# A change to a kernel

A Trainium2 kernel in Tile. Each change is traced through the code before it is run; then its result is given, and at the end why.

## The inputs

From the reference program:

~~~python
D_MODEL = 2048
BATCH = 1
SEQ = 256
DEPTH = 2
HEAD_DIM = 128
MIX_WIDTH = D_MODEL
ATTN_HEADS = (MIX_WIDTH // 2) // HEAD_DIM
ATTN_WIDTH = ATTN_HEADS * HEAD_DIM
GMLP_WIDTH = MIX_WIDTH - ATTN_WIDTH
GMLP_GROUPS = 8
GMLP_GROUP_DIM = GMLP_WIDTH // GMLP_GROUPS
CHUNK = 128
DILATED_BRANCHES = ((128, 1), (512, 4), (2048, 16))
ROPE_THETA = 10000.0
D_FF = 4 * D_MODEL
NORM_EPS = 1e-6
LN_EPS = 1e-5
IN_WIDTH = 3 * ATTN_WIDTH + 2 * GMLP_WIDTH
kernel_name = "hybrid_dilated_attn_gmlp_trunk"
_drawn_inputs = setup_inputs
def setup_inputs(seed: int = 0) -> dict:
    key = jax.random.key(seed)
    ks = jax.random.split(key, 13)
    f32 = jnp.float32
    nrm = lambda k, shape, s: jax.random.normal(k, shape, f32) * s
    return {
        "x": nrm(ks[0], (BATCH, SEQ, D_MODEL), 1.0),
        "norm1_g": 1.0 + nrm(ks[1], (DEPTH, D_MODEL), 0.02),
        "w_in": nrm(ks[2], (DEPTH, D_MODEL, IN_WIDTH), D_MODEL ** -0.5),
        "gmlp_ln_g": 1.0 + nrm(ks[3], (DEPTH, GMLP_GROUPS, GMLP_GROUP_DIM), 0.02),
        "gmlp_ln_b": nrm(ks[4], (DEPTH, GMLP_GROUPS, GMLP_GROUP_DIM), 0.02),
        "w_spatial": nrm(ks[5], (DEPTH, GMLP_GROUPS, CHUNK, CHUNK), CHUNK ** -0.5),
        "b_spatial": 1.0 + nrm(ks[6], (DEPTH, GMLP_GROUPS, CHUNK), 0.1),
        "w_out": nrm(ks[7], (DEPTH, MIX_WIDTH, D_MODEL), MIX_WIDTH ** -0.5),
        "norm2_g": 1.0 + nrm(ks[8], (DEPTH, D_MODEL), 0.02),
        "w_up": nrm(ks[9], (DEPTH, D_MODEL, D_FF), D_MODEL ** -0.5),
        "w_down": nrm(ks[10], (DEPTH, D_FF, D_MODEL), D_FF ** -0.5),
        "final_g": 1.0 + nrm(ks[11], (D_MODEL,), 0.02),
    }
def setup_inputs(seed=0):
    import zlib
    import numpy as np
    out = dict(_drawn_inputs(seed))
    spreads = {}
    factors = {'norm1_g': 3.218, 'gmlp_ln_g': 7.991, 'gmlp_ln_b': 8.0, 'final_g': 8.41, 'norm2_g': 8.0}
    for name, (base, spread) in spreads.items():
        noise = np.random.default_rng([zlib.crc32(name.encode()), seed]).standard_normal(out[name].shape)
        drawn = base * np.exp(spread * noise) if base else spread * noise
        out[name] = __import__('jax').numpy.asarray(drawn.astype(out[name].dtype))
    for name, factor in factors.items():
        out[name] = (out[name] * factor).astype(out[name].dtype)
    return out
~~~

## The kernel

This version passes the check below.

~~~python
import math
from contextlib import ExitStack
import concourse.bass as bass
import concourse.tile as tile
from concourse import mybir
from concourse._compat import with_exitstack
F32 = mybir.dt.float32
F32R = mybir.dt.float32r
I32 = mybir.dt.int32
AF = mybir.ActivationFunctionType
OP = mybir.AluOpType
AX = mybir.AxisListType
P = 128
D = 2048
S = 256
DEPTH = 2
KC = D // P
NH = 8
AW = NH * P
INW = 5 * AW
DFF = 4 * D
NORM_EPS = 1e-6
LN_EPS = 1e-5
SCALE = P ** -0.5
GC0 = math.sqrt(2.0 / math.pi)
GC1 = GC0 * 0.044715
MAGIC = float(0x5F3759DF)
BRANCHES = ((128, 1), (512, 4), (2048, 16))
NEG = -1.0e30
RAW_BUFS = 7
HI_BUFS = 6
LO_BUFS = 6
FRONT = ("cosR", "nr", "rv2", "rt2", "nhalf", "mx", "den")
BUDGET = 1.2
ORDER = {1: ((7, 10), (13, 14)), 6: ((12, 15), (2, 3), (7, 8)), 7: ((7, 10), (2, 3)), 8: ()}
FINAL = (7, 7, 6)
LAST = (4, 6, 8, 10, 0, 2, 12, 14)
USUAL = ((7, 9), (2, 3), (13, 14))
WARM = 11
HALVES = 5
BEHIND, BETWEEN = 3, 2
D_SCORES, D_NORM, D_TURN, D_VALUES = 2, 1, 3, 2
def constants():
    import numpy as np
    half = P // 2
    inv = (10000.0 ** (-np.arange(half, dtype=np.float64) / half)).astype(np.float32)
    ang = (np.arange(S, dtype=np.float32)[:, None] * inv[None, :]).astype(np.float64)
    cos, sin = np.cos(ang).T, np.sin(ang).T
    cos = np.concatenate([cos, cos], 0)
    sin = np.concatenate([-sin, sin], 0)
    d = P + np.arange(P)[:, None] - np.arange(2 * P)[None, :]
    n = np.zeros(d.shape)
    for window, dilation in BRANCHES:
        n += (d >= 0) & (d <= window) & (d % dilation == 0)
    mask = np.where(n > 0, np.log(np.maximum(n, 1)), NEG)
    tri = np.triu(np.ones((P, P)))
    return np.concatenate([cos, sin, mask, tri, np.eye(P)], 1).astype(np.float32)
@with_exitstack
def trunk(ctx: ExitStack, tc: tile.TileContext, layout, xT, consts, gains, w, b_sp, w_sp, out):
    nc = tc.nc
    ctx.enter_context(tc.manual_schedule())
    cp = ctx.enter_context(tc.tile_pool(name="cp", bufs=1))
    wp = ctx.enter_context(tc.tile_pool(name="wp", bufs=1))
    fp = ctx.enter_context(tc.tile_pool(name="fp", bufs=1))
    hp = ctx.enter_context(tc.tile_pool(name="hp", bufs=1))
    tp = ctx.enter_context(tc.tile_pool(name="tp", bufs=1))
    dp = ctx.enter_context(tc.tile_pool(name="dp", bufs=1, space=bass.MemoryType.DRAM))
    pacc = ctx.enter_context(tc.tile_pool(name="pacc", bufs=1, space=bass.MemoryType.PSUM))
    paux = ctx.enter_context(tc.tile_pool(name="paux", bufs=4, space=bass.MemoryType.PSUM))
    vec, act, pe = nc.vector, nc.scalar, nc.tensor
    ARENA = {}
    for tag, size, copies in (("spb", 1024, 1), ("wsp", 1024, 1), ("vt", 2048, 1), ("k", 512, 2), ("tmpA", 1024, 1),
                              ("q", 512, 1), ("p1", 512, 1), ("p0", 256, 1), ("pt", 384, 2), ("tmpB", 1024, 1)):
        ARENA[tag] = [sum(a[1] * a[2] for a in ARENA.values()), size, copies, 0]
    FIRST = 4096
    shared = [None]
    ar = tp.tile([P, sum(a[1] * a[2] for a in ARENA.values()) - FIRST], F32, name="ar")
    inner_flat = ar[:, 0:2048]
    inner = inner_flat.rearrange("p (k t) -> p k t", k=NH)
    stage, stage_one = ar[:, 2048:3840], ar[:, 3840:4096]
    rest_sums = ar[:, 4096:5120].rearrange("p (k t) -> p k t", k=4)
    def new_shared(dtype):
        shared[0] = tp.tile([P, FIRST], dtype, name="shared", tag="shared", bufs=1)
    def t32(name, shape, bufs=1, tag=None):
        if (tag or name) in ARENA:
            a = ARENA[tag or name]
            o = a[0] + a[3] % a[2] * a[1]
            a[3] += 1
            t = shared[0][:, o:o + math.prod(shape)] if o < FIRST else ar[:, o - FIRST:o - FIRST + math.prod(shape)]
            return t if len(shape) == 1 else t.rearrange("p (a b) -> p a b", a=shape[0])
        pool = fp if (tag or name) in FRONT else tp
        return pool.tile([P, *shape], F32, name=name, tag=tag or name, bufs=bufs)
    bank_at = [0]
    def acc_bank(i=None, of=4):
        if i is None:
            i = bank_at[0] = (bank_at[0] + 1) % of
        return pacc.tile([P, 512], F32, name=f"acc{i}", tag=f"acc{i}")
    def aux_bank():
        return paux.tile([P, 512], F32, name="aux", tag="aux")
    class Sub:
        loads, frees = True, 1
        def __init__(self, *spec):
            self.i = len(layout)
            self.kc, self.n = spec[-2:]
            layout.append(spec)
        def load(self, parts):
            self.raw = wp.tile([P, 1024], F32, name="raw", tag="raw", bufs=RAW_BUFS)
            m = 1024 // parts
            for j in range(parts):
                nc.sync.dma_start(self.raw[:, j * m:(j + 1) * m], w[self.i][:, j * m:(j + 1) * m])
        def high(self, parts, between=None):
            self.h = wp.tile([P, 1024], F32R, name="hi", tag="hi", bufs=HI_BUFS)
            self.hi = self.h.rearrange("p (k n) -> p k n", n=self.n)
            m = 1024 // parts
            for j in range(parts):
                if between and j:
                    between()
                act.activation(self.h[:, j * m:(j + 1) * m], self.raw[:, j * m:(j + 1) * m], AF.Copy)
        def low(self, parts, between=None):
            lo = wp.tile([P, 1024], F32R, name="lo", tag="lo", bufs=LO_BUFS)
            self.lo = lo.rearrange("p (k n) -> p k n", n=self.n)
            m = 1024 // parts
            for j in range(parts):
                r = slice(j * m, (j + 1) * m)
                if between and j:
                    between()
                vec.tensor_tensor(lo[:, r], self.raw[:, r], self.h[:, r].bitcast(F32), op=OP.subtract)
    class Top(Sub):
        def high(self, parts):
            h = wp.tile([P, 1024], F32R, name="hi", tag="hi", bufs=HI_BUFS)
            self.hi = h[:, 0:512].rearrange("p (k n) -> p k n", k=2)
            act.activation(self.hi, self.left(), AF.Copy)
        def low(self, parts):
            lo = wp.tile([P, 1024], F32R, name="lo", tag="lo", bufs=LO_BUFS)
            self.lo = lo[:, 0:512].rearrange("p (k n) -> p k n", k=2)
            vec.tensor_tensor(self.lo, self.left(), self.hi.bitcast(F32), op=OP.subtract)
        def left(self):
            return self.raw.rearrange("p (k n) -> p k n", k=2)[:, :, 0:256]
        def right(self):
            return self.raw.rearrange("p (k n) -> p k n", k=2)[:, :, 256:512]
        frees = 0
    class Bottom(Sub):
        left, right, frees = Top.left, Top.right, 0
    class Sums(Sub):
        loads = False
        def __init__(self, top, bottom, second):
            self.top, self.bottom, self.second = top, bottom, second
            self.n = 512
        def high(self, parts):
            t, b = self.top, self.bottom
            self.raw = (b if self.second else t).raw
            if not self.second:
                vec.tensor_tensor(t.left(), t.right(), t.left(), op=OP.subtract)
                vec.tensor_tensor(t.right(), b.right(), t.right(), op=OP.subtract)
            Sub.high(self, 1)
            if not self.second:
                vec.tensor_tensor(b.right(), b.right(), t.left(), op=OP.subtract)
                vec.tensor_tensor(b.left(), b.right(), b.left(), op=OP.subtract)
    con = cp.tile([P, 1024], F32, name="con")
    cols = cp.tile([P, (2 * DEPTH + 1) * KC + 2 * DEPTH * NH], F32, name="cols")
    g_all = cols[:, 0:(2 * DEPTH + 1) * KC].rearrange("p (a b) -> p a b", b=KC)
    lnb = cols[:, (2 * DEPTH + 1) * KC:].rearrange("p (a b c) -> p a b c", a=DEPTH, b=2)
    cos, sin = con[:, 0:256], con[:, 256:512]
    mask, tri, ident = con[:, 512:768], con[:, 768:896], con[:, 896:1024]
    ones = cp.tile([P, P], F32, name="ones")
    x = cp.tile([P, KC, S], F32, name="x")
    hs = hp.tile([P, KC, 2, S], F32R, name="hs")
    warm = cp.tile([P, 2], F32, name="warm")
    queue, due, behind = [], [], []
    now = [0]
    def later(delay, cost, fn):
        queue.append((now[0] + delay, cost, fn))
    def soon(delay, fn):
        due.append((now[0] + delay, fn))
    def run_due(calls=due):
        for item in [i for i in calls if i[0] <= now[0]]:
            calls.remove(item)
            item[1]()
    def run_queue(budget):
        while queue and queue[0][0] <= now[0] and budget > 0:
            _, cost, fn = queue.pop(0)
            budget -= cost
            fn()
    def run_until(done):
        while not done():
            queue.pop(0)[2]()
    def flush():
        for calls in (due, behind):
            while calls:
                calls.pop(0)[1]()
        run_until(lambda: not queue)
    class Norm:
        def __init__(self, g):
            self.g = g
            self.acc = []
        def chunks(self, c):
            self.chunks_high(c)
            self.chunks_low(c)
        def chunks_high(self, c, n=2):
            for j in range(c, c + n):
                act.activation(hs[:, j, 0, :], x[:, j, :], AF.Copy, scale=g_all[:, self.g, j:j + 1])
        def chunks_low(self, c, n=2):
            for j in range(c, c + n):
                vec.scalar_tensor_tensor(hs[:, j, 1, :], x[:, j, :], g_all[:, self.g, j:j + 1],
                                         hs[:, j, 0, :].bitcast(F32), op0=OP.mult, op1=OP.subtract)
        def square(self, c, alone=False):
            sq = t32("nsq", [2, S], tag="cross", bufs=2) if self.acc else t32("nacc", [2, S])
            if alone:
                for j in range(2):
                    act.activation(sq[:, j, :], x[:, c + j, :], AF.Square)
            else:
                act.activation(sq, x[:, c:c + 2, :], AF.Square)
            if not self.acc or alone:
                self.acc.append(sq)
            else:
                vec.tensor_tensor(self.acc[0], self.acc[0], sq, op=OP.add)
        def gain(self, c):
            for j in range(c, c + 2):
                act.activation(x[:, j, :], x[:, j, :], AF.Copy, scale=g_all[:, self.g, j:j + 1])
        def factor(self, root=None):
            ps = aux_bank()
            parts = [a[:, j, :] for a in self.acc for j in range(2)]
            for n, a in enumerate(parts):
                for tt in range(2):
                    pe.matmul(ps[:, tt:tt + 1], lhsT=a[:, tt * P:(tt + 1) * P], rhs=ones[:, 0:1],
                              start=(n == 0 and tt == 0), stop=(n == len(parts) - 1), skip_group_check=True)
            self.r = t32("nr", [2])
            rsqrt(vec, self.r, ps[:, 0:2], 1.0 / D, NORM_EPS, [2], root)
        def spread(self, copy=True):
            self.ps = aux_bank()
            for tt in range(2):
                pe.matmul(self.ps[:, tt * P:(tt + 1) * P], lhsT=self.r[:, tt:tt + 1].to_broadcast([P, P]), rhs=ident,
                          start=(tt == 0), stop=True, skip_group_check=True)
            if not copy:
                return
            self.R = t32("nR", [S])
            act.activation(self.R, self.ps[:, 0:S], AF.Copy)
    def rsqrt(e, y, src, scale, eps, shape, root=None):
        tag = "x".join(map(str, shape))
        v = t32("rv", shape, tag=f"rv{tag}")
        t = t32("rt", shape, tag=f"rt{tag}")
        if root is not None:
            act.activation(y, src, AF.Sqrt, bias=root, scale=scale)
        vec.tensor_scalar(v, src, scale, eps, op0=OP.mult, op1=OP.add)
        if root is not None:
            vec.reciprocal(y, y)
        else:
            vec.tensor_scalar(t.bitcast(I32), v.bitcast(I32), 1, None, op0=OP.logical_shift_right)
            e.tensor_scalar(y.bitcast(I32), t.bitcast(I32), -1.0, MAGIC, op0=OP.mult, op1=OP.add)
        for _ in range(3 if root is None else 1):
            if e is vec:
                vec.scalar_tensor_tensor(t, y, -0.5, y, op0=OP.mult, op1=OP.mult)
                vec.tensor_tensor(t, t, v, op=OP.mult)
                vec.scalar_tensor_tensor(y, t, 1.5, y, op0=OP.add, op1=OP.mult)
                continue
            e.tensor_tensor(t, y, y, op=OP.mult)
            e.tensor_tensor(t, t, v, op=OP.mult)
            e.tensor_scalar(t, t, -0.5, 1.5, op0=OP.mult, op1=OP.add)
            e.tensor_tensor(y, y, t, op=OP.mult)
    steps = []
    left_over = []
    summed, sum_parts = [True], [None]
    def sums_ready():
        run_until(lambda: summed[0])
    def collect(fn, *args, **kw):
        n = len(steps)
        fn(*args, **kw)
        part = steps[n:]
        del steps[n:]
        return part
    def transposed(name, l, row0, nk, col0, ncols, moving, after, between=None, apart=False, of=4, cols=None):
        cols = cols or range(0, ncols, 256)
        order = [(c, k) for c in cols for k in range(0, nk, 4)]
        if between:
            h = nk // 8
            order[h:2 * h], order[2 * h:3 * h] = order[2 * h:3 * h], order[h:2 * h]
        accs = {}
        for n, (c, k0) in enumerate(order):
            if between and n == nk // 4:
                mark(between)
            wt = Sub(name, l, row0 + k0 * P, col0 + c, 4, 256)
            def mm(wt=wt, k0=k0, c=c):
                two = apart and c == cols[-1]
                if k0 == 0:
                    accs[c] = [acc_bank(of=of), acc_bank(of=of)] if two else acc_bank(of=of)
                ps = accs[c]
                for cb in range(2):
                    o = ps[cb][:, 0:S] if two else ps[:, cb * S:(cb + 1) * S]
                    for k in range(4):
                        xs = moving(k0 + k)
                        hi, lo = (t[:, k, cb * P:(cb + 1) * P] for t in (wt.hi, wt.lo))
                        first, last = k0 + k == 0 and (two or cb == 0), k0 + k == nk - 1
                        for j, (lhs, rhs) in enumerate(((hi, 0), (lo, 0), (hi, 1))):
                            if left_over and 3 * k + j == BETWEEN:
                                for call in left_over:
                                    call()
                                left_over.clear()
                            pe.matmul(o, lhsT=lhs, rhs=xs[:, rhs, :], start=(first and j == 0), stop=(last and j == 2),
                                      skip_group_check=True)
            steps.append((wt, mm, (lambda c=c: after(c, accs[c])) if k0 + 4 == nk else None))
    def fast(name, l, row0, col0, tiles, slots, fresh, last, done):
        o = []
        for p in range(2):
            top, bottom = (cls(name, l, row0 + (4 * h + 2 * p) * P, col0, 2, 512) for h, cls in enumerate((Top, Bottom)))
            upper, lower = Sums(top, bottom, False), Sums(top, bottom, True)
            def mm(p=p, top=top, bottom=bottom, upper=upper, lower=lower):
                if p == 0:
                    o.extend(slots())
                half = tiles[0][0]
                sums_ready()
                extra = sum_parts[0]
                left, right = slice(0, 256), slice(256, 512)
                calls = []
                def product(n, a, lower_rows, tt, b, cols):
                    for k in range(2):
                        xh, xl = (a[:, 4 * lower_rows + 2 * p + k, i, tt * P:(tt + 1) * P] for i in range(2))
                        hi, lo = b.hi[:, k, cols], b.lo[:, k, cols]
                        for j, (lhs, rhs) in enumerate(((xh, hi), (xh, lo), (xl, hi))):
                            calls.append(lambda k=k, j=j, lhs=lhs, rhs=rhs: pe.matmul(
                                o[n], lhsT=lhs, rhs=rhs, start=(p == 0 and k == 0 and j == 0 and n in fresh),
                                stop=(n in last and p == 1 and k == 1 and j == 2), skip_group_check=True))
                for n, args in enumerate((
                        (half, 0, 0, top, left), (half, 1, 0, bottom, left), (extra, 1, 0, bottom, right),
                        (extra, 1, 1, upper, left), (extra, 0, 1, upper, right), (extra, 0, 0, lower, right),
                        (half, 1, 1, lower, left))):
                    product(n, *args)
                for call in calls[:-BEHIND]:
                    call()
                left_over.extend(calls[-BEHIND:])
            steps.append(((top, bottom, upper, lower), mm, (lambda: done(o)) if p and done else None))
    def natural(name, l, col0, ncols, after):
        for c in range(0, ncols, 512):
            acc = [None]
            for k0 in range(0, KC, 2):
                wt = Sub(name, l, k0 * P, col0 + c, 2, 512)
                def mm(wt=wt, k0=k0, acc=acc):
                    if k0 == 0:
                        acc[0] = [acc_bank(), acc_bank()]
                    for k in range(2):
                        for tt in range(2):
                            xh = hs[:, k0 + k, 0, tt * P:(tt + 1) * P]
                            xl = hs[:, k0 + k, 1, tt * P:(tt + 1) * P]
                            hi, lo = wt.hi[:, k, :], wt.lo[:, k, :]
                            ps = acc[0][tt]
                            pe.matmul(ps, lhsT=xh, rhs=hi, start=(k0 + k == 0), stop=False)
                            pe.matmul(ps, lhsT=xh, rhs=lo, start=False, stop=False)
                            pe.matmul(ps, lhsT=xl, rhs=hi, start=False, stop=(k0 + k == KC - 1))
                steps.append((wt, mm, (lambda c=c, acc=acc: after(c, acc[0])) if k0 + 2 == KC else None))
    def mark(fn):
        steps.append((None, fn, None))
    def from_hs(k):
        return hs[:, k, :, :]
    def from_tiles(tiles, n):
        return lambda k: tiles[k // n][0][:, k % n, :, :]
    def new_half(cell):
        cell[0] = tp.tile([P, NH, 2, S], F32R, name="half", tag="half", bufs=2)
    def gelu(z, u, then):
        act.activation(u, z, AF.Square)
        def inner():
            vec.scalar_tensor_tensor(u, u, GC0 / (4 * GC1), z, op0=OP.add, op1=OP.mult)
            act.activation(u, u, AF.Tanh, scale=8 * GC1)
            soon(1, outer)
        def outer():
            then(u, z)
        soon(1, inner)
    def pair(ps):
        return ps.rearrange("p (a b) -> p a b", a=2)
    def update(norm, c, ps, final, last):
        alone = last and final and c == KC - 2
        for j in range(2) if alone else [slice(0, 2)]:
            xj = x[:, c + j, :] if alone else x[:, c:c + 2, :]
            vec.tensor_tensor(xj, xj, ps[j][:, 0:S] if alone else pair(ps)[:, j, :], op=OP.add)
        if final:
            if not last:
                norm.chunks(c)
            norm.square(c, alone)
            if last:
                norm.gain(c)
    def layer(l, n1, n2, n3, last):
        par = {}
        def start():
            if l == 0:
                nc.scalar.dma_start(con, consts)
            new_shared(F32)
            sb = t32("spb", [NH, P])
            nc.scalar.dma_start(sb, bass.AP(tensor=b_sp.tensor, offset=b_sp.offset + l * AW,
                                            ap=[[0, P], [P, NH], [1, P]]))
            ws = t32("wsp", [NH, P])
            nc.scalar.dma_start(ws, w_sp[l])
            par["spb"], par["wsp"] = sb, ws
            nc.gpsimd.tensor_tensor(ws, ws, tri[:, None, :].to_broadcast([P, NH, P]), op=OP.mult)
            par["vt"] = t32("vt", [2, AW])
            par["heads"] = par["normed"] = 0
        def shift():
            for i in range(2):
                ps = aux_bank()
                pe.matmul(ps, lhsT=ones, rhs=par["wsp"][:, 4 * i:4 * i + 4, :].rearrange("p a b -> p (a b)"),
                          start=True, stop=True)
                for g in range(4 * i, 4 * i + 4):
                    sb = par["spb"][:, g, :]
                    vec.scalar_tensor_tensor(sb, ps[:, (g - 4 * i) * P:(g - 4 * i + 1) * P], lnb[:, l, 1, g:g + 1], sb,
                                             op0=OP.mult, op1=OP.add)
        if l:
            mark(start)
        mix_a, mix_g = [None], [None]
        qk = {}
        turned = []
        def after_v(c, ps):
            if l == 0 and c == 0:
                soon(7, lambda: values_in(c, ps))
            else:
                values_in(c, ps)
        def values_in(c, ps):
            for tt in range(2):
                act.activation(par["vt"][:, tt, c:c + 512], ps[tt], AF.Copy, scale=n1.r[:, tt:tt + 1])
        def rope():
            n1.spread()
            n1.cos, n1.sin = t32("cosR", [S]), t32("sinR", [S])
            vec.tensor_tensor(n1.cos, cos, n1.ps[:, 0:S], op=OP.mult)
            vec.tensor_tensor(n1.sin, sin, n1.ps[:, 0:S], op=OP.mult)
            n1.half = t32("nhalf", [2])
            vec.tensor_scalar(n1.half, n1.r, 0.5, None, op0=OP.mult)
        def after_qk(name, j, ps):
            o = t32(name, [2, S], bufs=2 if name == "k" else 1)
            ps = pair(ps)
            sw = t32("sw", [2, S], bufs=1, tag="tmpA")
            h = P // 2
            act.activation(sw[0:h], ps[h:P], AF.Copy)
            act.activation(sw[h:P], ps[0:h], AF.Copy)
            vec.tensor_tensor(o, ps, n1.cos[:, None, :].to_broadcast([P, 2, S]), op=OP.mult)
            vec.tensor_tensor(sw, sw, n1.sin[:, None, :].to_broadcast([P, 2, S]), op=OP.mult)
            vec.tensor_tensor(o, o, sw, op=OP.add)
            qk[name] = o
            if name == "q":
                q, k = qk["q"], qk["k"]
                later(D_SCORES, 3.0, lambda: scores(j, q, k))
        def scores(j, q, k):
            if turned:
                values(*turned.pop())
            else:
                spare = aux_bank()
                for h in range(2):
                    pe.matmul(spare[:, h * P:(h + 1) * P], lhsT=ones, rhs=ident, start=(h == 0), stop=True,
                              skip_group_check=True)
            s1, s0 = aux_bank(), aux_bank()
            for h in range(2):
                pe.matmul(s1[:, h * S:(h + 1) * S], lhsT=q[:, h, P:S], rhs=k[:, h, :], start=(h == 0), stop=True,
                          skip_group_check=True)
            for h in range(2):
                pe.matmul(s0[:, h * P:(h + 1) * P], lhsT=q[:, h, 0:P], rhs=k[:, h, 0:P], start=(h == 0), stop=True,
                          skip_group_check=True)
            p1, p0 = t32("p1", [2, S], bufs=1), t32("p0", [2, P], bufs=1)
            m = t32("mx", [2, 2])
            den = t32("den", [2, 2])
            for n, (s, p, w) in enumerate(((s1, p1, S), (s0, p0, P))):
                vec.scalar_tensor_tensor(p, s[:, 0:2 * w].rearrange("p (a b) -> p a b", a=2), SCALE,
                                         mask[:, None, 2 * P - w:].to_broadcast([P, 2, w]), op0=OP.mult, op1=OP.add)
                vec.tensor_reduce(m[:, n, :], p, axis=AX.X, op=OP.max, negate=True)
                for h in range(2):
                    act.activation(p[:, h, :], p[:, h, :], AF.Exp, bias=m[:, n, h:h + 1],
                                   accum_out=den[:, n, h:h + 1])
            later(D_NORM, 1.5, lambda: normalise(j, p1, p0, den))
        def normalise(j, p1, p0, den):
            vec.reciprocal(den, den)
            for n, p in enumerate((p1, p0)):
                for h in range(2):
                    act.activation(p[:, h, :], p[:, h, :], AF.Copy, scale=den[:, n, h:h + 1])
            later(D_TURN, 0.5, lambda: turn(j, p1, p0))
        def turn(j, p1, p0):
            pts = []
            for h in range(2):
                ps = aux_bank()
                for n, src in enumerate((p0[:, h, :], p1[:, h, 0:P], p1[:, h, P:S])):
                    pe.transpose(ps[:, n * P:(n + 1) * P], src, ident)
                pt = t32("pt", [3 * P], bufs=2)
                act.activation(pt, ps[:, 0:3 * P], AF.Copy)
                pts.append(pt)
            turned.append((j, pts))
            if j == 3:
                later(D_VALUES, 1.0, lambda: values(*turned.pop()))
        def values(j, pts):
            ps = aux_bank()
            vt = par["vt"]
            for h in range(2):
                c = (2 * j + h) * P
                pe.matmul(ps[:, h * S:(h + 1) * S], lhsT=vt[:, 0, c:c + P], rhs=pts[h][:, 0:S], start=(h == 0),
                          stop=False, skip_group_check=True)
                pe.matmul(ps[:, h * S + P:(h + 1) * S], lhsT=vt[:, 1, c:c + P], rhs=pts[h][:, S:3 * P], start=False,
                          stop=True, skip_group_check=True)
            if mix_a[0] is None:
                new_half(mix_a)
            to_half(mix_a[0], 2 * j, ps.rearrange("p (a b) -> p a b", a=2))
            par["heads"] += 1
        def to_half(t, c, src, wait=False):
            act.activation(t[:, c:c + 2, 0, :], src, AF.Copy)
            def low():
                vec.tensor_tensor(t[:, c:c + 2, 1, :], src, t[:, c:c + 2, 0, :].bitcast(F32), op=OP.subtract)
            if wait:
                behind.append((now[0] + 1, low))
            else:
                low()
        def after_gv(c, ps):
            z, u = t32("gz", [2, 512], tag="tmpB"), t32("gu", [2, 512], tag="tmpA")
            for tt in range(2):
                act.activation(z[:, tt, :], ps[tt], AF.Copy, scale=n1.half[:, tt:tt + 1])
            def then(u, z):
                run_until(lambda: par["heads"] == 4)
                if c == 0:
                    par["y"] = t32("gy", [2, AW], tag="vt")
                    par["mv"] = t32("mv", [2, NH, 2])
                vec.scalar_tensor_tensor(par["y"][:, :, c:c + 512], u, 1.0, z, op0=OP.add, op1=OP.mult)
                later(1, 1.5, lambda: stats(c // P))
            gelu(z, u, then)
        def stats(g0):
            y, mv = par["y"], par["mv"]
            st = t32("bst", [2, 4, 6])
            for tt in range(2):
                for g in range(4):
                    vec.bn_stats(st[:, tt, g, :], y[:, tt, (g0 + g) * P:(g0 + g + 1) * P])
            for tt in range(2):
                for g in range(4):
                    vec.bn_aggr(mv[:, tt, g0 + g, :], st[:, tt, g, :])
            later(0, 1.0, lambda: layer_norm(g0))
        def layer_norm(g0):
            y, mv = par["y"], par["mv"]
            r = t32("lr", [2, 4])
            rsqrt(nc.gpsimd, r, mv[:, :, g0:g0 + 4, 1], 1.0, LN_EPS, [2, 4])
            for g in range(4):
                for tt in range(2):
                    yg = y[:, tt, (g0 + g) * P:(g0 + g + 1) * P]
                    nc.gpsimd.tensor_scalar(yg, yg, mv[:, tt, g0 + g, 0:1], r[:, tt, g:g + 1],
                                            op0=OP.subtract, op1=OP.mult)
            par["normed"] += 4
        def spatial(g0):
            run_until(lambda: par["normed"] > g0)
            ps = aux_bank()
            for h in range(2):
                for c in range(2):
                    pe.matmul(ps[:, (2 * h + c) * P:(2 * h + c + 1) * P],
                              lhsT=par["y"][:, c, (g0 + h) * P:(g0 + h + 1) * P],
                              rhs=par["wsp"][:, g0 + h, :], start=(h == 0 and c == 0), stop=True, skip_group_check=True)
            return ps
        def after_gu(c, ps):
            z, u = t32("uz", [2, S], tag="tmpB"), t32("ug", [2, S], tag="tmpA")
            vec.scalar_tensor_tensor(z, pair(ps), 0.5, n1.R[:, None, :].to_broadcast([P, 2, S]), op0=OP.mult, op1=OP.mult)
            def then(u, z):
                ps = spatial(c // P)
                vec.scalar_tensor_tensor(u, u, 1.0, z, op0=OP.add, op1=OP.mult)
                soon(1, lambda: gate(c // P, u, ps))
            gelu(z, u, then)
        def gate(g0, u, ps):
            sp = t32("sp", [2, S], tag="cross", bufs=2)
            for h in range(2):
                g = g0 + h
                vec.scalar_tensor_tensor(sp[:, h, :].rearrange("p (a b) -> p a b", a=2),
                                         ps[:, h * S:(h + 1) * S].rearrange("p (a b) -> p a b", a=2),
                                         lnb[:, l, 0, g:g + 1],
                                         par["spb"][:, g, None, :].to_broadcast([P, 2, P]),
                                         op0=OP.mult, op1=OP.add)
            vec.tensor_tensor(u, u, sp, op=OP.mult)
            if mix_g[0] is None:
                new_half(mix_g)
            to_half(mix_g[0], g0, u)
        base = len(steps)
        natural("w_in", l, 2 * AW, AW, after_v)
        d = 0
        if l == 0:
            d = 9
            for i in range(KC // 4):
                hook(base + 6 + i, lambda i=i: (n1.square(4 * i), n1.square(4 * i + 2)))
            hook(base + 4, start)
        hook(base + d + 3, n1.factor)
        hook(base + d + 6, rope)
        hook(base + d + 8, shift)
        for j in range(4):
            transposed("w_in", l, 0, KC, AW + j * 256, 256, from_hs, lambda c, ps, j=j: after_qk("k", j, ps))
            transposed("w_in", l, 0, KC, j * 256, 256, from_hs, lambda c, ps, j=j: after_qk("q", j, ps))
        natural("w_in", l, 4 * AW, AW, after_gv)
        transposed("w_in", l, 0, KC, 3 * AW, AW, from_hs, after_gu)
        both = from_tiles([mix_a, mix_g], NH)
        transposed("w_out", l, 0, KC, 0, D, both, lambda c, ps: update(n2, c // P, ps, True, False), between=flush)
        hid = [[None] for _ in range(8)]
        def wide(t):
            return t[:, None, :].to_broadcast([P, 2, S])
        def squared():
            n2.spread()
            n2.r2, n2.R2 = t32("nr2", [2]), t32("nR2", [S])
            act.activation(n2.r2, n2.r, AF.Square)
            act.activation(n2.R2, n2.R, AF.Square)
        def after_down(e, c, ps):
            if e == 8:
                update(n3, c, ps, True, last)
            elif c < 12:
                vec.tensor_tensor(pair(ps), pair(ps), wide(n2.R2), op=OP.mult)
                update(n3, c, ps, False, last)
            elif e == 1:
                act.activation(rest_sums[:, c - 12:c - 10, :], pair(ps), AF.Copy)
            else:
                y = rest_sums[:, c - 12:c - 10, :]
                vec.tensor_tensor(y, y, pair(ps), op=OP.add)
        def rest_in(c):
            y = rest_sums[:, c - 12:c - 10, :]
            vec.tensor_tensor(y, y, wide(n2.R2), op=OP.mult)
            vec.tensor_tensor(x[:, c:c + 2, :], x[:, c:c + 2, :], y, op=OP.add)
        def after_up(e):
            def f(c, ps):
                if hid[e][0] is None:
                    new_half(hid[e])
                z = inner[:, c // P:c // P + 2, :]
                if e < 7:
                    act.activation(z, pair(ps), AF.Relu)
                else:
                    vec.scalar_tensor_tensor(z, pair(ps), 0.0, wide(n2.R), op0=OP.max, op1=OP.mult)
                act.activation(z, z, AF.Square)
                to_half(hid[e][0], c // P, z, True)
                if c == 768:
                    summed[0] = False
                    if e == 0:
                        new_shared(F32R)
                        sum_parts[0] = shared[0].rearrange("p (k h t) -> p k h t", k=NH, h=2)
                    later(1, 1.5, sums)
            return f
        def sums():
            a11, a12, a21, a22 = (inner[:, 4 * k:4 * k + 4, t * P:(t + 1) * P] for t in range(2) for k in range(2))
            vec.tensor_tensor(a22, a21, a22, op=OP.add)
            vec.tensor_tensor(a21, a11, a21, op=OP.subtract)
            vec.tensor_tensor(a11, a22, a11, op=OP.subtract)
            vec.tensor_tensor(a12, a12, a11, op=OP.subtract)
            def parts(k):
                to_half(sum_parts[0], k, inner[:, k:k + 2, :])
                summed[0] = k == 6
            for k in range(0, 8, 2):
                later(0, 0.6, lambda k=k: parts(k))
        def combine(place, c, banks, o=None):
            d1, d2, d3, d5, d7, d6, d4 = (place[:, 256 * n:256 * (n + 1)] for n in range(7))
            p1, p2, p3, p5, p7, p6, p4 = o or (d1, d2, d3, d5, d7, d6, d4)
            if o:
                act.activation(d1, p1, AF.Copy)
            vec.tensor_tensor(d2, d1, p2, op=OP.add)
            vec.tensor_tensor(d6, d1, p6, op=OP.add)
            vec.tensor_tensor(d7, d6, p7, op=OP.add)
            vec.tensor_tensor(d6, d6, p5, op=OP.add)
            vec.tensor_tensor(d3, d6, p3, op=OP.add)
            vec.tensor_tensor(d4, d7, d4, op=OP.subtract)
            if o:
                vec.tensor_tensor(d4, d4, p4, op=OP.subtract)
            vec.tensor_tensor(d7, d7, p5, op=OP.add)
            def scale():
                for tt, out in enumerate(((d2, d3), (d4, d7))):
                    for d in out:
                        act.activation(d, d, AF.Copy, scale=n2.r2[:, tt:tt + 1])
            soon(3, scale)
            wait = 6 if o else 7
            soon(wait, lambda: turn_back(c, d2, d4, banks[0]))
            soon(wait + (1 if o else 2), lambda: turn_back(c + 2, d3, d7, banks[1]))
        def turn_back(c, first, second, bank):
            ps = bank()
            for j in range(2):
                for tt, src in enumerate((first, second)):
                    o = j * S + tt * P
                    pe.transpose(ps[:, o:o + P], src[:, j * P:(j + 1) * P], ident)
            soon(1, lambda: update(n3, c, ps, False, last))
        def halves(bank):
            return [bank[:, 0:256], bank[:, 256:512]]
        held = []
        def sevenths():
            if not held:
                held.extend(h for _ in range(4) for h in halves(aux_bank()))
            return held[6:8]
        def slots_first():
            seventh = sevenths()[1]
            return held[0:6] + [seventh]
        def slots_other(g, banks):
            seventh = sevenths()[g - 1]
            banks[:] = [acc_bank(2), acc_bank(3), acc_bank(1 - bank_at[0])]
            return [h for b in banks for h in halves(b)] + [seventh]
        far = [dp.tile([P, 256 if g == 0 else 7 * 256], F32, name=f"far{l}{g}") for g in range(3)]
        def put(e, g, r):
            src = stage[:, r] if g else stage_one
            nc.gpsimd.dma_start(far[g][:, r], src, **({} if e == max(g, 1) else {"accum_op": OP.add}))
        def seventh_out(e, o):
            act.activation(stage_one, o[6], AF.Copy)
            put(e, 0, slice(0, 256))
        def first_done(e):
            def f(o):
                if e < 7:
                    soon(5, lambda: seventh_out(e, o))
                else:
                    soon(10, lambda: nc.gpsimd.dma_start(stage[:, 1536:1792], far[0]))
                    soon(15, lambda: combine(stage, 0, [aux_bank] * 2, o))
                    for i, c in enumerate((12, 14)):
                        soon(17 + 2 * i, lambda c=c: rest_in(c))
            return f
        def other_done(e, g, banks):
            here = [lambda i=i: acc_bank(i) for i in (2, 3)]
            def rest(o):
                act.activation(stage[:, 1536:1792], o[6], AF.Copy)
                for i in range(4):
                    soon(2 * i, lambda r=slice(512 * i, min(512 * (i + 1), 1792)): move(r))
                if e == FINAL[g]:
                    soon(9, lambda: combine(stage, 4 * g, here))
            def move(r):
                if e < FINAL[g]:
                    put(e, g, r)
                else:
                    nc.gpsimd.dma_start(stage[:, r], far[g][:, r], accum_op=OP.add)
            def f(o):
                for i in (2, 0, 1):
                    act.activation(stage[:, 512 * i:512 * (i + 1)], banks[i], AF.Copy)
                soon(5, lambda: rest(o))
            return f
        base = len(steps)
        for e in range(9):
            up, down, quick = [], [], []
            if e == 8:
                mark(lambda: bank_at.__setitem__(0, 1))
            if e < 8:
                up = collect(transposed, "w_up", l, 0, KC, e * 1024, 1024, from_hs, after_up(e), of=2)
            if e:
                w = 512 * len(ORDER.get(e, USUAL))
                hidden = [hid[e - 1]]
                down = collect(transposed, "w_down", l, (e - 1) * 1024, 8, w, D - w, from_tiles(hidden, NH),
                               lambda c, ps, e=e, w=w: after_down(e, (c + w) // P, ps),
                               apart=last and e == 8, of=2 if e < 8 else 4,
                               cols=None if e < 8 else [c * P for c in LAST])
                for g, at in enumerate(ORDER.get(e, USUAL)):
                    banks = []
                    quick += zip(at, collect(fast, "w_down", l, (e - 1) * 1024, 512 * g, hidden,
                                             (lambda g=g, banks=banks: slots_other(g, banks)) if g else slots_first,
                                             (0, 2, 4, 6) if g or e == 1 else (6,), range(7) if g or e == 7 else (6,),
                                             other_done(e, g, banks) if g else first_done(e)))
            quick = dict(quick)
            for i, one in enumerate(up + down):
                if i in quick:
                    steps.append(quick[i])
                steps.append(one)
        if last:
            hook(base + 4, lambda: act.activation(warm[:, 0:1], ones[:, 0:1], AF.Sqrt))
        hook(base + 1, n2.factor)
        hook(base + 2, squared)
    hooks = {}
    def hook(i, fn):
        hooks.setdefault(i, []).append(fn)
    norms = [Norm(i) for i in range(2 * DEPTH + 1)]
    for l in range(DEPTH):
        layer(l, norms[2 * l], norms[2 * l + 1], norms[2 * l + 2], l == DEPTH - 1)
    subs = [u for wt, _, _ in steps if wt is not None for u in (wt if isinstance(wt, tuple) else (wt,))]
    n_load, n_high, n_low, n_raw = [0], [0], [0], [0]
    xv = xT.rearrange("(k p) t -> p k t", p=P)
    def load_more():
        while n_load[0] < len(subs):
            if not subs[n_load[0]].loads:
                n_load[0] += 1
                continue
            if n_raw[0] == RAW_BUFS:
                return
            c = 2 * n_load[0]
            if 0 < c < KC:
                nc.sync.dma_start(x[:, c:c + 2, :], xv[:, c:c + 2, :])
            subs[n_load[0]].load(2 if n_load[0] < HALVES else 1)
            n_load[0] += 1
            n_raw[0] += 1
    def high_to(n, parts=1):
        while n_high[0] < min(n, len(subs)):
            if not subs[n_high[0]].loads:
                low_to(n_high[0] - subs[n_high[0]].second)
            subs[n_high[0]].high(parts)
            n_high[0] += 1
    def low_to(n, parts=1):
        while n_low[0] < min(n, len(subs)):
            subs[n_low[0]].low(parts)
            n_raw[0] -= subs[n_low[0]].frees
            n_low[0] += 1
    nc.scalar.dma_start(x[:, 0:1, :], xv[:, 0:1, :])
    nc.scalar.dma_start(cols, gains)
    nc.scalar.dma_start(x[:, 1:2, :], xv[:, 1:2, :])
    vec.memset(ones, 1.0)
    vec.memset(warm[:, 1:2], NORM_EPS)
    act.activation(warm[:, 0:1], ones[:, 0:1], AF.Tanh)
    spare = aux_bank()
    for _ in range(WARM):
        pe.matmul(spare[:, 0:P], lhsT=ones, rhs=ones, start=True, stop=True)
    load_more()
    for i in range(2):
        one = i == 0
        subs[i].high(2, lambda: norms[0].chunks_high(2 * i, 2 - one))
        subs[i].low(2, lambda: norms[0].chunks_low(2 * i, 2 - one))
        if one:
            norms[0].chunks_high(1, 1)
            norms[0].chunks_low(1, 1)
    n_high[0] = n_low[0] = 2
    n_raw[0] -= 2
    done = 0
    for n, (wt, mm, after) in enumerate(steps):
        now[0] = done
        if wt is None:
            mm()
        else:
            ahead = min(2 + max(done - 10, 0) // 2, LO_BUFS - 2)
            if done + 2 < KC // 2:
                norms[0].chunks(2 * done + 4)
            high_to(min(done + 2 + ahead, HALVES), 2)
            high_to(done + 2 + ahead)
            run_due()
            low_to(min(done + 1 + ahead, HALVES), 2)
            low_to(done + 1 + ahead)
            run_due(behind)
            load_more()
            mm()
            done += len(wt) if isinstance(wt, tuple) else 1
            if after is not None:
                after()
        for fn in hooks.get(n, []):
            fn()
        run_queue(BUDGET)
    flush()
    n = norms[-1]
    n.factor(warm[:, 1:2])
    n.spread(copy=False)
    ov = out.rearrange("(k p) t -> p k t", p=P)
    for c, w in [(0, 1), (1, 1)] + [(c, 2) for c in range(2, KC, 2)]:
        r = slice(c, c + w)
        vec.tensor_tensor(x[:, r, :], x[:, r, :], n.ps[:, None, 0:S].to_broadcast([P, w, S]), op=OP.mult)
        nc.sync.dma_start(ov[:, r, :], x[:, r, :])
def kernel(x, norm1_g, w_in, gmlp_ln_g, gmlp_ln_b, w_spatial, b_spatial, w_out, norm2_g, w_up, w_down, final_g):
    import numpy as np
    import concourse.bacc as bacc
    from concourse.bass_utils import run_bass_kernel_spmd
    a = {k: np.asarray(v) for k, v in locals().items() if k not in ("np", "bacc", "run_bass_kernel_spmd")}
    gains = np.stack([v for l in range(DEPTH) for v in (a["norm1_g"][l], a["norm2_g"][l])] + [a["final_g"]])
    norm = np.stack([a["gmlp_ln_g"], a["gmlp_ln_b"]], 1)
    arrays = {
        "xT": a["x"][0].T,
        "consts": constants(),
        "gains": np.concatenate([gains.reshape(-1, P).T, norm.reshape(-1, P).T], 1),
        "b_sp": a["b_spatial"],
        "w_sp": a["w_spatial"].transpose(0, 3, 1, 2),
    }
    arrays = {f"in_{k}": np.ascontiguousarray(v) for k, v in arrays.items()}
    nc = bacc.Bacc("TRN2", target_bir_lowering=False, num_devices=1)
    def dram(k, shape, kind="ExternalInput"):
        return nc.dram_tensor(k, shape, F32, kind=kind).ap()
    ap = {k: dram(k, v.shape) for k, v in arrays.items()}
    count = sum(a[k].size for k in ("w_in", "w_out", "w_up", "w_down")) // (P * 1024)
    layout = []
    with tile.TileContext(nc) as tc:
        trunk(tc, layout, ap["in_xT"], ap["in_consts"], ap["in_gains"], dram("in_w", (count, P, 1024)),
              ap["in_b_sp"], ap["in_w_sp"], dram("out", (D, S), "ExternalOutput"))
    w = np.empty((count, P, 1024), np.float32)
    for i, (k, l, r0, c0, kc, n) in enumerate(layout):
        w[i].reshape(P, kc, n)[:] = a[k][l, r0:r0 + kc * P, c0:c0 + n].reshape(kc, P, n).transpose(1, 0, 2)
    arrays["in_w"] = w
    r = run_bass_kernel_spmd(nc, [arrays], core_ids=[0])
    return np.ascontiguousarray(r.results[0]["out"].T)[None]
~~~

## The check

Each version is built for the chip and then run in the instruction-level simulator with its race detector on. The run must end, and the outputs must be finite and agree with the reference within bounds. A version can fail by a data race, a semaphore race, a deadlock, NaN or inf, wrong values, a read of memory that it has not written, or a refusal by the build. The simulator fills memory that was never written with NaN and refuses most reads of bytes that still belong to an earlier tile. Tile gives a tile its slot at its first write; tiles of one tag take their slots in the order in which the code first writes them, while other ready work may be reordered; a deadlock over slots is found when the kernel is built.

## Change 1, to the kernel above

~~~diff
--- before.py
+++ after.py
@@ -32,7 +32,7 @@
 LO_BUFS = 6
 FRONT = ("cosR", "nr", "rv2", "rt2", "nhalf", "mx", "den")
 BUDGET = 1.2
-ORDER = {1: ((7, 10), (13, 14)), 6: ((12, 15), (2, 3), (7, 8)), 7: ((7, 10), (2, 3)), 8: ()}
+ORDER = {1: ((7, 10), (13, 14)), 6: ((12, 15), (2, 3), (9, 10)), 7: ((7, 10), (2, 3)), 8: ()}
 FINAL = (7, 7, 6)
 LAST = (4, 6, 8, 10, 0, 2, 12, 14)
 USUAL = ((7, 9), (2, 3), (13, 14))
~~~

### Trace

1. The diff has one hunk. `ORDER[6]`, entry g=2, changes from `(7, 8)` to `(9, 10)`. It moves the two `fast` steps of g=2 in pass e=6 later. Touched indirectly are PSUM tags acc0 to acc3, the shared aux half `held[7]`, `stage`, and every `soon` call counted from that point. No shape, operand or DMA size changes.

2. Layout of e=6. `up` has 4 columns × 4 k-groups = 16 steps. `w` = 1536, so `down` covers 512 columns: 2 × 2 = 4 steps. `steps.append(quick[i])` comes before step i. New order: 0, 1, g1p0, 2, g1p1, 3..8, g2p0, 9, g2p1, 10, 11, g0p0, 12, 13, 14, g0p1, 15, then down 0..3. An ordinary step adds 1 to `done`; a fast step adds `len(wt)` = 4.

3. Does the third bank of g=2 clash with the up columns? `acc_bank(1 - bank_at[0])` is taken at g2p0, inside column 512, which took its bank at up[8]. The other bank belonged to column 256, evacuated by `after_up` after up[7]. Column 768 takes that bank at up[12], after g2p1 and the copies `act.activation(stage[...], banks[i], AF.Copy)`. This closes.

4. Is `held[7]` overwritten too soon? g=2 uses `sevenths()[1]`, and so does g=0 through `slots_first`. Let `now` at g2p1 be D. Then up[10] is D+4, up[11] is D+5 and g0p0 is D+6. `soon(5, lambda: rest(o))` fires at D+5, so `o[6]` is copied before the start flag of g0p0. The three `left_over` matmuls go out inside up[10], before that copy. This closes too.

5. The later calls follow. `rest` at D+5 sets moves due at D+5, +7, +9 and +11, and, since `FINAL[2]` is 6, `combine` at D+14. Remaining `now` values: up[12] D+10, up[13] D+11, up[14] D+12, g0p1 D+13, up[15] D+17, down 0..3 at D+18 to D+21. Pass e=7 goes on with index 0 at D+22, index 1 at D+23, g1p0 at D+24, index 2 at D+28 and g1p1 at D+29. `combine` misses D+13 and runs at D+17. All four moves ran by D+11, so its input is complete in code order.

6. Inside `combine`, `o` is None, so `wait` = 7. `turn_back(8, ...)` is due at D+24 with `acc_bank(2)`, and `turn_back(10, d3, d7, ...)` at D+26 with `acc_bank(3)`. Do these fall clear of g=1 in e=7? The first runs in `run_due()` of g1p0, just before its `mm()`. The second can only run at index 2, D+28, between g1p0 and g1p1.

7. The old placement counts as a cross-check, with E as `now` at g2p1: `rest` E+5, g0p0 E+8, up[12] E+12, up[14] E+14 with `combine`. The turns come at E+21 (down 1) and E+23 (down 3), and the last update at E+24 (index 0 of e=7). g1p0 is E+26. Both banks were finished before `slots_other`.

8. Now the acc3 tag, which has the pool default of one buffer. g1p0 calls `slots_other`, whose `acc_bank(3)` makes tile T; product matmuls write it. At D+28 `turn_back` calls `acc_bank(3)` again, making U in the same slot, and `pe.transpose(ps[:, o:o + P], ...)` writes it. T is not finished: g1p1 at D+29 still accumulates into `o[2]` and `o[3]`, and `f` then reads it. U's first write waits for T's release, which waits for those later accesses.

9. Could reordering on the PE queue let g1p1 pass the transposes? T's last reader is `act.activation(stage[:, 512:1024], banks[1], AF.Copy)`. The blocked transposes read `d3` = stage[512:768]. That copy overwrites what they read and comes later in code, so it waits for them. They wait for U's slot, and the slot waits for the copy. The cycle closes even without PE order. The Trainium skill's PSUM page also has matmuls start and complete in program order, and under the kernel's `tc.manual_schedule()` that is the written order, which blocks g1p1 behind the transposes.

10. The first turn, at D+24, takes acc2 and g1p0 takes acc2 again at once. Its reader `update` is due at D+25 and issued at D+28, on VectorE. It does not itself need g1p0's result, so this alone need not lock.

11. Ranking: the acc3 cycle is certain, since the counts are static, and precedes any numerical result. Banks in step 3 and the shared half in step 4 hold. The forecast is a deadlock over the acc3 slot, likely found while the kernel is built, with the stage overlap as the second edge of the cycle.

Verdict before the run: it deadlocks (chance of passing: 3 in 100).

### Result

The version deadlocked.

~~~text
DeadlockException: Deadlock detected!
Tile acc2_10662 (needed by I-10665, InstMatmult from kernel.py::319) is waiting for a slot of tag 'acc2' (without tag= or offset=, a tile's tag is its name) of pool 'pacc' (bufs=1); all of that tag's slots are held by acc2_10653.
Tile hi_10704 (needed by I-10705, InstActivation from kernel.py::118) is waiting for a slot of tag 'hi' (without tag= or offset=, a tile's tag is its name) of pool 'wp' (bufs=6); all of that tag's slots are held by hi_10485, hi_10520, hi_10561, hi_10590, hi_10621, hi_10651.
Tile raw_10730 (needed by I-10731, InstDMACopy from kernel.py::110) is waiting for a slot of tag 'raw' (without tag= or offset=, a tile's tag is its name) of pool 'wp' (bufs=7); all of that tag's slots are held by raw_10413, raw_10415, raw_10454, raw_10489, raw_10594, raw_10625, raw_10660.
If the tiles on a line above must be live at the same time, raise bufs= for their tag or give some of them another tag.
  line 846, in kernel: with tile.TileContext(nc) as tc:
~~~

## Trying a fix

Step 10 dismissed the bank that locks. I-10665 is the first g1p0 product; acc2_10653 belongs to `turn_back(8, ...)`, emitted at D+24 in that step's `run_due()`. Its `update` waits until D+28, behind `high_to`. There hi_10704, for sub D+30, needs the slot of sub D+24, which g1p0 reads. Preparing sub D+31 first calls `low_to`, so VectorE waits for hi_10704 before `update`. Hence acc2 waits for `update`, `update` for hi, hi for g1p0, and g1p0 for acc2. The acc3 overlap of step 8 lies behind it. `(9, 10)` made `combine`, due D+14, miss g0p1 at D+13 and slip to D+17. A repair must finish both turns and updates before D+24; making `combine` due one count earlier does so without moving any fast step.

~~~diff
--- before.py
+++ after.py
@@ -699,5 +699,5 @@
                     soon(2 * i, lambda r=slice(512 * i, min(512 * (i + 1), 1792)): move(r))
                 if e == FINAL[g]:
-                    soon(9, lambda: combine(stage, 4 * g, here))
+                    soon(8, lambda: combine(stage, 4 * g, here))
             def move(r):
                 if e < FINAL[g]:
~~~

With 8, `combine` runs at D+13, after the last move at D+11; `scale` follows at D+17, the turns at D+20 and D+22, the updates at D+21 and D+23, all before g1p0 at D+24. The line also serves g=1 in e=7: counted from that pass's index 0, the last moves run at 19, `combine` at 20, `scale` at 26, turns at 27 and 29. The remaining risk is VectorE waiting for the accumulating DMA, which depends on nothing later. Chance of passing: 91 in 100.

The patched version passed the check.

The run confirms that `soon(8, ...)` removes the deadlock and that the delayed calls no longer clash. It does not test the acc3 overlap by itself, and the patched version was not run on a chip. The patch cures the fault for the check and keeps `(9, 10)`. The line also moves g=1's `combine` in e=7, and in e=6 the last update clears g1p0 by a single `done` count. The try's "before D+24" is stricter than needed: an update due at D+24 runs in that step's `run_due()`, ahead of g1p0's `mm()`.

## Why change 1 failed

A one-buffer PSUM tile is released only after its last access, here a read, and under `tc.manual_schedule()` that reader runs behind everything written before it on its engine. The Trainium skill's PSUM page gives the VectorE queue as strict FIFO; the one-buffer rule follows from `pacc` and the message. That the build also kept the code's order on VectorE shows in the report: the inputs of `update` were ready, yet acc2_10653 was not freed. Before the change, by step 7's counts, the last update stood ahead of the next fast step, so no weight tile queued before it needed a slot that this fast step had to free.

On a chip. The build stops while the instructions are being ordered, so no program exists and nothing reaches a chip.

The trace in hindsight. The forecast of a deadlock was right, but the reported cycle is not the one it ranked first. Steps 5 and 6 decided it, and they hold: `combine` runs at D+17 and the turns at D+24 and D+28.

Step 10 is false in "this alone need not lock": it looked at what the update reads, not at what is queued ahead of it. Step 11's "a deadlock over the acc3 slot" is false for the report, which names acc2.

The acc3 cycle of steps 8 and 9 follows from the code, but no message names it. The patched version lacks it, since its second turn falls at D+22, before g1p0.

To carry over. When a change moves steps that drive delayed calls, recount where each tile of a delayed call is taken and where its last reader is issued. Then check whether work queued before that reader on its in-order engine waits, directly or through another engine, for slots that the next user of the tile's slot must free.
